# A change to a kernel

A Trainium2 kernel in raw Bass. Each change is traced through the code before it is run; then its result is given, and at the end why.

## The inputs

From the reference program:

~~~python
D_MODEL = 1024
BATCH = 1
SEQ = 256
DEPTH = 1
DEC_BATCH = 8
DEC_SEQ = 1
PAST_LEN = 2048
PAGE_SIZE = 128
GLA_HEADS = 4
GLA_KEY_WIDTH = D_MODEL // 2
GLA_VAL_WIDTH = D_MODEL
GLA_DK = GLA_KEY_WIDTH // GLA_HEADS
GLA_DV = GLA_VAL_WIDTH // GLA_HEADS
GLA_GATE_RANK = 16
GLA_GATE_TAU = 16.0
GLA_CHUNK = 64
RG_WIDTH = D_MODEL
RG_BLOCKS = 8
RG_BLOCK_W = RG_WIDTH // RG_BLOCKS
CONV_W = 4
RG_C = 8.0
N_BRANCH = 2
N_IN = 2 * GLA_KEY_WIDTH + 2 * GLA_VAL_WIDTH + GLA_GATE_RANK + RG_WIDTH + N_BRANCH * D_MODEL
N_EXPERTS = 32
TOP_K = 4
D_EXPERT = D_MODEL
SWIGLU_LIMIT = 7.0
SWIGLU_ALPHA = 1.702
MOE_BLOCK = 128
DEEPNORM_ALPHA = (2.0 * DEPTH) ** 0.25
DEEPNORM_BETA = (8.0 * DEPTH) ** -0.25
LN_EPS = 1e-5
kernel_name = 'gla_rglru_moe_deepnorm_step'
~~~

The reference program's inputs, by name, type and shape:

~~~text
x_prompt: float32 [1, 256, 1024]
x_sample: float32 [8, 1, 1024]
state_gla: float32 [1, 8, 4, 128, 256]
state_rglru: float32 [1, 8, 1024]
state_conv: float32 [1, 8, 3, 1024]
ln1_g: float32 [1, 1024]
ln1_b: float32 [1, 1024]
w_in: float32 [1, 1024, 6160]
gla_w_a2: float32 [1, 16, 512]
gla_b_a: float32 [1, 512]
gla_norm_g: float32 [1, 1024]
rg_conv_w: float32 [1, 4, 1024]
rg_conv_b: float32 [1, 1024]
rg_w_a: float32 [1, 8, 128, 128]
rg_b_a: float32 [1, 1024]
rg_w_x: float32 [1, 8, 128, 128]
rg_b_x: float32 [1, 1024]
rg_lambda: float32 [1, 1024]
b_merge: float32 [1, 2048]
w_branch: float32 [1, 2, 1024, 1024]
w_o: float32 [1, 1024, 1024]
ln2_g: float32 [1, 1024]
ln2_b: float32 [1, 1024]
router_w: float32 [1, 1024, 32]
router_b: float32 [1, 32]
moe_w_gu: float32 [1, 32, 1024, 2048]
moe_b_gu: float32 [1, 32, 2048]
moe_w_down: float32 [1, 32, 1024, 1024]
moe_b_down: float32 [1, 32, 1024]
~~~

## The kernel

This version passes the check below. Parts that the changes do not touch are left out, as marked.

~~~python
from contextlib import ExitStack
import concourse.bass as bass
from concourse import mybir
F32 = mybir.dt.float32
BF16 = mybir.dt.bfloat16
F32R = mybir.dt.float32r
I32 = mybir.dt.int32
ALU = mybir.AluOpType
ACT = mybir.ActivationFunctionType
AX_X = mybir.AxisListType.X
P = 128
D = 1024
NB = D // P
SEQ, DEC = 256, 8
T = SEQ + DEC
H, DK, DV = 4, 128, 256
CH = 64
NCH = SEQ // CH
RANK = 16
CW = 4
CIN = CW - 1 + SEQ + DEC * CW
COUT = CIN - (CW - 1)
E = 32
SPLITS = 3
CAP = 64
PAIRS = E // 2
PASSES = -(-T // CAP)
F = D
ALPHA = 2.0 ** 0.25
EPS = 1e-5
LIMIT, SWISH = 7.0, 1.702
TILES = [(0, P), (P, P), (2 * P, DEC)]
NT = len(TILES)
FAR = 4096.0
WCOL = 256
SLOT = NB * T
PACK = {}
# ... lines 38 to 43 left out
NPACK = _at
OUT_CONVP, OUT_CONVS, OUT_HP, OUT_HS = 0, 24, 24 + 192, 24 + 192 + 8
NOUT = OUT_HS + NB * DEC
def mixer_jobs():
    jobs = [f"xr{n}" for n in range(NB)] + ["low"]
    jobs += [f"k{n}" for n in range(H)]
    for n in range(NB):
        jobs += [f"r{n}", f"i{n}"]
    jobs += [f"q{n}" for n in range(H)] + [f"v{n}" for n in range(NB)]
    jobs += [f"z{n}" for n in range(H)] + [f"g{n}" for n in range(NB)]
    jobs += [f"vt{t}{s}" for t in range(NT) for s in range(2)] + [f"kt{t}" for t in range(NT)] + ["sc"]
    jobs += [f"m{n}" for n in range(2 * NB)] + [f"b1{n}" for n in range(NB)]
    jobs += ["od0", "od1"] + [f"ot{n}" for n in range(NB)] + [f"b0{n}" for n in range(NB)]
    jobs += [f"wo{n}" for n in range(6)] + [f"yt{t}0" for t in range(NT)]
    jobs += [f"wo{n}" for n in range(6, NB)] + [f"yt{t}1" for t in range(NT)]
    jobs += [f"xt{n}" for n in range(4)] + [f"xt{n}" for n in range(4, NB)] + ["lg", "rk"]
    return jobs
def build(nc, xT, w_in, w_branch, w_o, gla_w_a2, rg_w_a, rg_w_x, state_gla, pack, b_gu, ln1_g, ln1_b, ln2_g, ln2_b,
          router_b, w_gu, w_down, b_down, y_prompt, y_sample, gla_prompt, gla_sample, small):
    jobs = mixer_jobs()
# ... lines 64 to 68 left out
    tiles = []
    def add_tiles(name, matrix, col, blocks):
        for b in range(0, blocks, 2):
            tiles.append((name, b, matrix, col + b * P))
# ... lines 73 to 79 left out
    add_tiles("b0", w_branch[0, 0], 0, NB)
# ... lines 81 to 83 left out
    NSPLIT = len(split_jobs)
    split_of = {n: p for p, n in enumerate(split_jobs)}
    with ExitStack() as ctx:
        def sb(name, shape, dt=F32):
            return ctx.enter_context(nc.sbuf_tensor(name, shape, dt))
        def ps(name, shape):
            return ctx.enter_context(nc.psum_tensor(name, shape, F32))
        def sem(name):
            return ctx.enter_context(nc.semaphore(name))
# ... lines 93 to 97 left out
        dstate = [gu_w[:, 5 + i // 2, (i % 2) * D:(i % 2 + 1) * D] for i in range(4)]
        x_in = sb("x_in", [P, NB, T])
        WB = NB * P
# ... lines 101 to 107 left out
        def slot(i, first=0, size=SLOT):
            return arena[:, i * SLOT + first:i * SLOT + first + size]
        def blocks(ap, n):
            return ap.rearrange("p (n t) -> p n t", n=n)
        HALF = H * T
# ... lines 113 to 122 left out
        qT = blocks(slot(8, HALF, HALF), H)
# ... lines 124 to 136 left out
        otok = slot(8, 0, NT * D).rearrange("p (t n) -> p t n", t=NT)
# ... lines 138 to 149 left out
        HF = F // 2
# ... lines 151 to 161 left out
        b3 = slot(1, 1024, F).bitcast(BF16)[0:3 * E, :]
        braw = gu_w[0:3 * E, 4, :]
        y2 = slot(0, 0, NT * D).rearrange("p (t n) -> p t n", t=NT)
        consts = sb("consts", [P, NPACK])
        def con(name):
            a, w = PACK[name]
            return consts[:, a:a + w]
# ... lines 169 to 171 left out
        before = sb("before", [P, P])
        ones = sb("ones", [P, P])
        causal = sb("causal", [P, CH])
        keep = sb("keep", [P, T])
# ... lines 176 to 179 left out
        rb = sb("rb", [P, E])
        Sg = sb("Sg", [P, H, DV])
        km = slot(9, 1088, 2 * H * DK)[0:DEC, :].rearrange("p (a n) -> p a n", a=2)
        rest = [ytok[:, 0, :], ytok[:, 1, :], Sg[:, :, :].rearrange("p h v -> p (h v)")]
        ebl = sb("ebl", [P, H, NCH])
        ebd = sb("ebd", [P, H, DEC])
        qd = sb("qd", [P, H, DEC])
        odT = sb("odT", [P, NB, DEC])
        sp_ = sb("sp_", [P, 5, NB])
        st = sb("st", [P, NT, H, 6])
        mv = sb("mv", [P, NT, H, 2])
        rs = sb("rs", [P, 2, NT * H])
        st1 = sb("st1", [P, NT, 2, 6])
        mv1 = sb("mv1", [P, NT, 2])
# ... lines 194 to 208 left out
        NRX = (PASSES + 1) * E
# ... lines 210 to 218 left out
        ob = ps("ob", [P, 2, 512])
        GATE, UP, DOWN, ACTT = (pool4[:, i, :] for i in range(4))
        GATH, SCAT, SCAT2 = ub, ob, ub
        last_bank = [ub[:, 0, :], ub[:, 1, :], ob[:, 1, :], pool4[:, 2, :], pool4[:, 3, :], ob[:, 0, :]]
        tile_in = [sem(f"tile_in{i}") for i in range(4)]
        filled = [sem(f"filled{i}") for i in range(4)]
        drained = [sem(f"drained{i}") for i in range(4)]
        x_hi, x_lo, w_hi, w_lo_first, w_lo = (sem(n) for n in ("x_hi", "x_lo", "w_hi", "w_lo_first", "w_lo"))
        x_again = sem("x_again")
        x_landed, pack_in, low_in, a2_in, gate_in = (sem(n) for n in ("x_landed", "pack_in", "low_in", "a2_in", "gate_in"))
        ln_in, ln2_in, rb_in, bdn_in = (sem(n) for n in ("ln_in", "ln2_in", "rb_in", "bdn_in"))
        dst_in = [sem(f"dst_in{i}") for i in range(4)]
        dst_out = [sem(f"dst_out{i}") for i in range(4)]
        stored = sem("stored")
        stored_early = sem("stored_early")
        pool_c = sem("pool_c")
# ... lines 235 to 240 left out
        km_done, d_full, d_done, od_full, od_sb = (sem(n) for n in ("km_done", "d_full", "d_done", "od_full", "od_sb"))
# ... lines 242 to 248 left out
        braw_in, b3_step, oh_ready = sem("braw_in"), sem("b3_step"), sem("oh_ready")
# ... lines 250 to 261 left out
        def bank(name):
            return pool4[:, job[name] % 4, :]
        def open_job(eng, name):
            i = job[name]
            if i >= 4:
                eng.wait_ge(drained[i % 4], i // 4)
        def wait_filled(eng, name):
            eng.wait_ge(filled[job[name] % 4], job[name] // 4 + 1)
        def wait_drained(eng, name):
            eng.wait_ge(drained[job[name] % 4], job[name] // 4 + 1)
        fl = lambda name: filled[job[name] % 4]
        dr = lambda name: drained[job[name] % 4]
        def raw_block(p):
            i, half = tile_of[split_jobs[p]]
            return ring[:, i % 4, :, half * P:(half + 1) * P]
        def wait_raw(eng, p):
            i = tile_of[split_jobs[p]][0]
            eng.wait_ge(tile_in[i % 4], 16 * (i // 4 + 1))
        class Steps:
            def __init__(self, eng, s):
                self.eng, self.s, self.n, self.base = eng, s, 0, 0
            def done(self, ins):
                ins.then_inc(self.s, 1)
                self.n += 1
            def settle(self):
                self.eng.wait_ge(self.s, self.base + self.n)
        def moe_loops(eng, body):
            with eng.Fori(0, PAIRS) as pair:
                body(pair, pair)
            eng.wait_ge(flag_done, 1)
            over = eng.value_load(flag[0:1, 0:1], min_val=0, max_val=1)
            with eng.If(over == 1):
                with eng.Fori(1, PASSES) as turn:
                    with eng.Fori(0, PAIRS) as pair:
                        body(turn * PAIRS + pair, pair)
        block = ctx.enter_context(nc.Block())
        @block.sync
        def _(sp):
            sp.dma_start(x_raw, xT).then_inc(x_landed, 16)
            for i, (name, b, matrix, col) in enumerate(tiles):
                if i >= 4:
                    former = tiles[i - 4]
                    wait_filled(sp, f"{former[0]}{former[1] + 1}")
                sp.dma_start(ring[:, i % 4, :, :],
                             matrix[:, col:col + WCOL].rearrange("(k p) n -> p k n", p=P)).then_inc(tile_in[i % 4], 16)
                if i == 0:
                    sp.dma_start(consts[:, :], pack).then_inc(pack_in, 16)
                    sp.dma_start(low_w[:, :, :], w_in[0, :, low0:low0 + RANK].rearrange("(k p) n -> p k n", p=P)
                                 ).then_inc(low_in, 16)
                    sp.dma_start(a2[:, :], gla_w_a2[0]).then_inc(a2_in, 16)
                if name == "b1" and b == NB - 2:
                    wait_filled(sp, f"m{2 * NB - 1}")
                    sp.dma_start(x_in[:, :, :], xT).then_inc(x_again, 16)
                if i == 2:
                    for part in range(3):
                        sp.dma_start(braw[part * E:(part + 1) * E, :], b_gu[0]).then_inc(braw_in, 16)
                if i == 1:
                    sp.dma_start(gate_w[:, 0, :, :], rg_w_a[0].rearrange("n c d -> c n d")).then_inc(gate_in, 16)
                    sp.dma_start(gate_w[:, 1, :, :], rg_w_x[0].rearrange("n c d -> c n d")).then_inc(gate_in, 16)
            sp.wait_ge(b3_step, 5)
            for i in range(4):
                sp.wait_ge(dst_out[i], 32)
            def body(it, pair):
                for j in range(2):
                    n = it * 2 + j
                    for k in range(NB):
                        sp.wait_ge(gu_used, n * NB + k + 1)
                        sp.dma_start(gu_w[:, k, :], w_gu[0, bass.ds(pair * 2 + j, 1), k * P:(k + 1) * P, :]
                                     .rearrange("e p n -> (e p) n")).then_inc(gu_in[k], 16)
                    for k in range(NB):
                        sp.wait_ge(dn_used, n * NB + k + 1)
                        sp.dma_start(dn_w[:, k, :], w_down[0, bass.ds(pair * 2 + j, 1), k * P:(k + 1) * P, :]
                                     .rearrange("e p n -> (e p) n")).then_inc(dn_in[k], 16)
            moe_loops(sp, body)
            for t, (first, rows) in enumerate(TILES):
                sp.wait_ge(y2_done, t + 1)
                dst = y_prompt[0, first:first + rows, :] if t < 2 else y_sample.rearrange("b s d -> (b s) d")
                sp.dma_start(dst, y2[0:rows, t, :]).then_inc(stored, 16)
            sp.wait_ge(stored, 16 * NT)
        @block.gpsimd
        def _(pool):
            g = nc.gpsimd
            g.memset(ident[:, :], 0.0).then_inc(pool_c, 1)
            g.memset(ones[:, :], 1.0).then_inc(pool_c, 1)
            g.memset(keep[:, :], 1.0).then_inc(pool_c, 1)
            g.iota(iota[:, :], pattern=[[1, CAP]], base=0, channel_multiplier=0,
                   allow_small_or_imprecise_dtypes=True).then_inc(pool_c, 1)
            pool.wait_ge(pool_c, 4)
            g.affine_select(out=ident[:, :], in_=ident[:, :], compare_op=ALU.not_equal, fill=1.0, base=0,
                            pattern=[[-1, P]], channel_multiplier=1).then_inc(pool_c, 1)
            g.affine_select(out=before[:, :], in_=ones[:, :], compare_op=ALU.is_gt, fill=0.0, base=0,
                            pattern=[[1, P]], channel_multiplier=-1).then_inc(pool_c, 1)
            for c in range(2):
                pool.wait_ge(pool_c, 6 + c)
                g.affine_select(out=causal[c * CH:(c + 1) * CH, :], in_=ones[c * CH:(c + 1) * CH, 0:CH],
                                compare_op=ALU.is_ge, fill=0.0, base=0, pattern=[[1, CH]],
                                channel_multiplier=-1).then_inc(pool_c, 1)
            pool.wait_ge(pool_c, 8)
            g.memset(keep[:, 0:SEQ:CH], 0.0).then_inc(pool_c, 1)
            g.memset(keep[:, SEQ:T], 0.0).then_inc(pool_c, 1)
            for part in range(3):
                pool.wait_ge(pool_c, 10 + part)
                g.iota(which[part * E:(part + 1) * E, :], pattern=[[0, CAP]], base=0, channel_multiplier=1,
                       allow_small_or_imprecise_dtypes=True).then_inc(pool_c, 1)
            pool.wait_ge(pool_c, 13)
            g.iota(eid[:, 0:E], pattern=[[1, E]], base=0, channel_multiplier=0,
                   allow_small_or_imprecise_dtypes=True).then_inc(pool_c, 1)
            pool.wait_ge(pool_c, 14)
            g.memset(eid[:, E:E + 1], 0.0).then_inc(pool_c, 1)
            def low_part(p):
                pool.wait_ge(w_hi, p + 1)
                if p > 2:
                    pool.wait_ge(w_lo, p - 2)
                g.tensor_tensor(wl[p % SPLITS][:, :, :], raw_block(p), wh[p % SPLITS][:, :, :], ALU.subtract
                                ).then_inc(w_lo, 1)
            BIASED = 15
            for p in range(2, BIASED):
                low_part(p)
            pool.wait_ge(w_lo, BIASED - 2)
            pool.wait_ge(braw_in, 48)
            def bias_part(part):
                r = slice(0, (3 - part) * E)
                if part:
                    g.tensor_tensor(braw[r, :], braw[r, :], b3[r, :], ALU.subtract).then_inc(b3_step, 1)
                    pool.wait_ge(b3_step, 2 * part)
                g.tensor_copy(b3[r, :], braw[r, :]).then_inc(b3_step, 1)
                pool.wait_ge(b3_step, 2 * part + 1)
            pool.wait_ge(pool_c, 15)
            bias_part(0)
            for p in range(BIASED, NSPLIT - NB - 4):
                low_part(p)
                if p == NSPLIT - 2 * NB + 2:
                    pool.wait_ge(w_lo, p - 1)
                    bias_part(1)
                    bias_part(2)
            for b in range(DEC):
                i = b % 4
                if b >= 4:
                    pool.wait_ge(d_done, b - 3)
                    pool.wait_ge(od_full, b - 3)
                    pool.dma_start(gla_sample[0, b - 4].rearrange("h p v -> p h v"),
                                   dstate[i].rearrange("p (h v) -> p h v", h=H)).then_inc(dst_out[i], 16)
                    low_part(NSPLIT - NB + b)
                    pool.wait_ge(dst_out[i], 16)
                pool.dma_start(dstate[i].rearrange("p (h v) -> p h v", h=H),
                               state_gla[0, b].rearrange("h p v -> p h v")).then_inc(dst_in[i], 16)
                if b == 3:
                    pool.dma_start(rb[:, :], router_b.partition_broadcast(P).rearrange("p a e -> p (a e)")).then_inc(rb_in, 16)
                    for p in range(NSPLIT - NB - 4, NSPLIT - NB + 4):
                        low_part(p)
            for b in range(4, DEC):
                pool.wait_ge(d_done, b + 1)
                pool.wait_ge(od_full, b + 1)
                pool.dma_start(gla_sample[0, b].rearrange("h p v -> p h v"),
                               dstate[b % 4].rearrange("p (h v) -> p h v", h=H)).then_inc(dst_out[b % 4], 16)
            pool.wait_ge(s_done, NCH * H)
            pool.dma_start(gla_prompt[0, 0].rearrange("h p v -> p h v"), Sg[:, :, :]).then_inc(stored_early, 16)
# ... lines 419 to 421 left out
            wait_filled(pool, "b16")
            pool.dma_start(ln1[:, 0, :], ln1_g.partition_broadcast(P).rearrange("p a e -> p (a e)")).then_inc(ln_in, 16)
            pool.dma_start(ln1[:, 1, :], ln1_b.partition_broadcast(P).rearrange("p a e -> p (a e)")).then_inc(ln_in, 16)
            wait_drained(pool, "b07")
            pool.dma_start(ln2[:, 0, :], ln2_g.partition_broadcast(P).rearrange("p a e -> p (a e)")).then_inc(ln2_in, 16)
            pool.dma_start(ln2[:, 1, :], ln2_b.partition_broadcast(P).rearrange("p a e -> p (a e)")).then_inc(ln2_in, 16)
            wait_drained(pool, "wo7")
            g.memset(eo, 0.0).then_inc(eo_zero, 1)
# ... lines 430 to 439 left out
            for i, t in enumerate((2, 0, 1)):
                rows = TILES[t][1]
                y = rest[t][0:rows, :]
                if t == 2:
                    pool.wait_ge(xp_hi, 2)
                    g.tensor_tensor(y, x1[0:rows, t, :], xparts[t][0][0:rows, :], ALU.subtract).then_inc(xp_r1_small, 1)
                else:
                    pool.wait_ge(xp_r2, i)
# ... lines 448 to 452 left out
        def _(pe):
            mm = nc.tensor.matmul
            def project(name, rhs):
                i, half = tile_of[name]
                pe.wait_ge(tile_in[i % 4], 16 * (i // 4 + 1))
                open_job(pe, name)
                for k in range(NB):
                    last = mm(bank(name)[:, 0:T], ring[:, i % 4, k, half * P:(half + 1) * P], rhs[:, k, :],
                              start=(k == 0), stop=(k == NB - 1))
                last.then_inc(fl(name), 1)
            def project_x(name):
                p = split_of[name]
                pe.wait_ge(w_hi, p + 1)
                pe.wait_ge(*((w_lo_first, p + 1) if p < 2 else (w_lo, p - 1)))
                open_job(pe, name)
                h, l = wh[p % SPLITS], wl[p % SPLITS]
                for k in range(NB):
                    if p == 0:
                        pe.wait_ge(x_lo, k + 1)
                    for w, x in ((h, xh[:, k, :]), (h, xl[k]), (l, xh[:, k, :])):
                        last = mm(bank(name)[:, 0:T], w[:, k, :], x, start=(k == 0 and w is h and x is not xl[k]),
                                  stop=(k == NB - 1 and w is l))
                last.then_inc(fl(name), 1)
            def turn(name, pieces):
                open_job(pe, name)
                for out, in_ in pieces:
                    rows = in_.shape[0]
                    last = nc.tensor.transpose(out, in_, ident[0:rows, 0:rows])
                last.then_inc(fl(name), 1)
# ... lines 482 to 557 left out
            for b in range(DEC):
                pe.wait_ge(km_done, b + 1)
                pe.wait_ge(s_done, NCH * H)
                if b:
                    pe.wait_ge(d_done, b)
                for h in range(H):
                    last = mm(ub[:, h // 2, (h % 2) * DV:(h % 2 + 1) * DV], km[:, b % 2, h * DK:(h + 1) * DK],
                              vtok[0:DEC, 2, h * DV:(h + 1) * DV], start=True, stop=True)
                last.then_inc(d_full, 1)
                project_x(f"m{NB + b}")
                pe.wait_ge(d_done, b + 1)
                for n in range(NB):
                    h, col = n // 2, (n % 2) * P
                    last = mm(ob[:, 0, n * DEC + b:n * DEC + b + 1],
                              dstate[b % 4][:, h * DV + col:h * DV + col + P], qd[:, h, b:b + 1],
                              start=(b == 0 and n == 0), stop=True, skip_group_check=True)
                last.then_inc(od_full, 1)
            pe.wait_ge(od_full, DEC)
            pe.sem_inc(gu_used, NB)
            pe.wait_ge(rg_done, 2)
            for n in range(NB):
                project(f"b1{n}", hs)
            pe.wait_ge(od_sb, 1)
            for s in range(2):
                name = f"od{s}"
                turn(name, [(bank(name)[0:DEC, c * P:(c + 1) * P], odT[:, 4 * s + c, :]) for c in range(4)])
            pe.wait_ge(o_norm, NT)
            for n in range(NB):
                name = f"ot{n}"
                turn(name, [(bank(name)[:, first:first + rows], otok[0:rows, t, n * P:(n + 1) * P])
                            for t, (first, rows) in enumerate(TILES)])
            for n in range(NB):
                wait_drained(pe, f"ot{n}")
            for n in range(NB):
                project(f"b0{n}", oT)
            for n in range(NB):
                wait_drained(pe, f"b0{n}")
            for s in range(2):
                for n in (range(6), range(6, NB))[s]:
# ... lines 597 to 607 left out
            def logits(k):
                wait_drained(pe, f"xt{k}")
                return mm(ob[0:E, 0, 0:T], router_w[:, k, :], x1T[:, k, :], start=(k == 0), stop=(k == NB - 1))
# ... lines 611 to 631 left out
            def gather():
                for n in range(NB):
                    for t in range(NT):
                        for part in range(3):
                            last = mm(GATH[:, n // 4, n % 4 * P:(n % 4 + 1) * P], xparts[t][part][:, n * P:(n + 1) * P],
                                      pick[:, t, :], start=(t == 0 and part == 0), stop=(t == NT - 1 and part == 2))
                last.then_inc(gath_done, 1)
            def turn_weights(done):
                for t, (first, rows) in enumerate(TILES):
                    last = nc.tensor.transpose(SCAT[:, 0, first:first + rows], wpick[0:rows, t, :],
                                               ident[0:rows, 0:rows])
                last.then_inc(done, 1)
# ... lines 644 to 648 left out
            def body(it, pair):
                for j in range(2):
                    n = it * 2 + j
                    if j == 0:
                        pe.wait_ge(xg_ready, it + 1)
                    pe.wait_ge(gu_read, n + 1)
                    pe.wait_ge(oh_ready, n + 1)
                    quarters = [((GATE, UP)[f // 2][f % 2 * CAP:(f % 2 + 1) * CAP, :], slice(f * HF, (f + 1) * HF))
                                for f in range(4)]
                    for out, cols in quarters:
                        mm(out, oh[:, :], b3[:, cols], start=True, stop=False)
                    for k in range(NB):
                        pe.wait_ge(gu_in[k], n * 16 + 16)
                        for out, cols in quarters:
                            last = mm(out, xg[:, k, j * CAP:(j + 1) * CAP], gu_w[:, k, cols],
                                      start=False, stop=(k == NB - 1))
                        last.then_inc(gu_used, 1)
                    if j == 0:
                        pe.wait_ge(wpicked, it + 1)
                        pe.wait_ge(scat_read, it * 5 + 1)
                        turn_weights(scat_done)
                        pe.wait_ge(eo_ready, n + 1)
                        for d in range(4):
                            pe.wait_ge(scat_read, it * 5 + 2 + max(d - 1, 0))
                            for x in range(2):
                                last = mm((SCAT, SCAT2)[d % 2][:, x, 0:T], eo[:, (2 * d + x) * P:(2 * d + x + 1) * P],
                                          swT, start=True, stop=True)
                            last.then_inc(scat_done, 1)
                    else:
                        pe.wait_ge(picked, it + 2)
                        pe.wait_ge(scat_read, it * 5 + 6)
                        gather()
                    pe.wait_ge(act_ready, n + 1)
                    for c in range(4):
                        last = nc.tensor.transpose(ACTT[:, c * P:(c + 1) * P], act_s[:, c * P:(c + 1) * P], ident[:, :])
                    last.then_inc(act_tr, 1)
                    pe.wait_ge(actt_ready, n + 1)
                    pe.wait_ge(eo_ready, n + 1)
                    for k in range(NB):
                        pe.wait_ge(dn_in[k], n * 16 + 16)
                        for s in range(2):
                            last = mm(DOWN[s * CAP:(s + 1) * CAP, :], act_t[:, k % 4, k // 4 * CAP:(k // 4 + 1) * CAP],
                                      dn_w[:, k, s * HF:(s + 1) * HF], start=(k == 0), stop=(k == NB - 1))
                        last.then_inc(dn_used, 1)
# ... lines 693 to 712 left out
        def _(sc):
            me = Steps(sc, act)
            a = nc.scalar.activation
            def high_part(p):
                if p >= NSPLIT:
                    return
                if p >= SPLITS:
                    wait_filled(sc, split_jobs[p - SPLITS])
                wait_raw(sc, p)
                nc.scalar.copy(wh[p % SPLITS][:, :, :], raw_block(p)).then_inc(w_hi, 1)
            def after(name):
                high_part(split_of[name] + SPLITS)
# ... lines 725 to 782 left out
            sc.wait_ge(b_done, 2)
            a(zb[:, :, 0:SEQ], zb[:, :, 0:SEQ], ACT.Exp, scale=-1.0 / 16).then_inc(b_exp, 1)
            for n in range(NB):
                wait_filled(sc, f"g{n}")
                a(gT[:, n, :], bank(f"g{n}")[:, 0:T], ACT.Sigmoid).then_inc(gsig, 1)
                after(f"g{n}")
            for t, (first, rows) in enumerate(TILES):
                for s in range(2):
                    name = f"vt{t}{s}"
                    wait_filled(sc, name)
                    nc.scalar.copy(vtok[0:rows, t, s * 512:(s + 1) * 512], bank(name)[0:rows, :]).then_inc(dr(name), 1)
            def merge_gate(n):
                wait_filled(sc, f"m{n}")
                dst = mgla[:, n, :] if n < NB else mrg[:, n - NB, :]
                a(dst, bank(f"m{n}")[:, 0:T], ACT.Sigmoid, bias=con("b_merge")[:, n:n + 1]).then_inc(dr(f"m{n}"), 1)
                after(f"m{n}")
            sc.wait_ge(gla_in, 5)
            for name in ("kt0", "kt1", "kt2"):
                wait_filled(sc, name)
            for c in range(NCH):
                if c % 2 == 1:
                    sc.wait_ge(o_full, c + 1)
                    nc.scalar.copy(otok[:, c // 2, :], ob[:, :, :].rearrange("p a n -> p (a n)")).then_inc(o_read, 1)
                merge_gate(2 * c)
                merge_gate(2 * c + 1)
            for b in range(DEC):
                merge_gate(NB + b)
            sc.wait_ge(od_full, DEC)
            nc.scalar.copy(odT[:, :, :].rearrange("p n b -> p (n b)"), ob[:, 0, 0:NB * DEC]).then_inc(od_sb, 1)
            sc.wait_ge(o_var, 1)
            a(rs[:, 0, 0:2 * H], rs[:, 0, 0:2 * H], ACT.Sqrt).then_inc(o_std, 1)
            for s in range(2):
                wait_filled(sc, f"od{s}")
                nc.scalar.copy(otok[0:DEC, 2, s * 512:(s + 1) * 512], bank(f"od{s}")[0:DEC, :]).then_inc(dr(f"od{s}"), 1)
            sc.wait_ge(o_var, 2)
            a(rs[0:DEC, 0, 2 * H:3 * H], rs[0:DEC, 0, 2 * H:3 * H], ACT.Sqrt).then_inc(o_std, 1)
            for n in range(NB):
                wait_filled(sc, f"ot{n}")
            for s in range(2):
                for t, (first, rows) in enumerate(TILES):
                    name = f"yt{t}{s}"
                    wait_filled(sc, name)
                    nc.scalar.copy(ytok[0:rows, t, s * 512:(s + 1) * 512], bank(name)[0:rows, :]).then_inc(dr(name), 1)
            sc.wait_ge(y_var, 1)
            a(rs1[:, 0, :], rs1[:, 0, :], ACT.Sqrt).then_inc(y_std, 1)
            def x1_hi(t):
                rows = TILES[t][1]
                if t == 2:
                    sc.wait_ge(x1_small, 2)
                    sc.wait_ge(xp_zero, 3)
                else:
                    sc.wait_ge(x1_done, t + 1)
                nc.scalar.copy(xparts[t][0][0:rows, :], x1[0:rows, t, :]).then_inc(xp_hi, 1)
            def x1_mid(t):
                rows = TILES[t][1]
                if t == 2:
                    sc.wait_ge(xp_r1_small, 1)
                else:
                    sc.wait_ge(xp_r1, t + 1)
                nc.scalar.copy(xparts[t][1][0:rows, :], rest[t][0:rows, :]).then_inc(xp_mid, 1)
            for n in range(NB):
                wait_filled(sc, f"xt{n}")
                a(x1T[:, n, :], bank(f"xt{n}")[:, 0:T], ACT.Identity, bias=con("ln1_b")[:, n:n + 1],
                  scale=con("ln1_g")[:, n:n + 1]).then_inc(dr(f"xt{n}"), 1)
                if n in (4, 5, 6):
                    x1_hi({4: 0, 5: 2, 6: 1}[n])
# ... lines 849 to 863 left out
            def body(it, pair):
                for j in range(2):
                    n = it * 2 + j
                    sc.wait_ge(gclip, n + 1)
                    a(sbuf_, gbuf, ACT.Sigmoid, scale=SWISH).then_inc(sig_done, 1)
                    sc.wait_ge(act_tr, n + 1)
                    nc.scalar.copy(act_t, ACTT.rearrange("p (c s) -> p c s", c=4)).then_inc(actt_ready, 1)
                    if j == 1:
                        sc.wait_ge(gath_done, it + 2)
                        nc.scalar.copy(xg, GATH[:, :, :].rearrange("p a n -> p (a n)").rearrange("p (n c) -> p n c", n=NB)
                                       ).then_inc(xg_ready, 1)
                    sc.wait_ge(dn_used, n * NB + 2 * NB)
                    sc.wait_ge(scat_done, it * 5 + 5)
                    for s in range(2):
                        last = nc.scalar.copy(eo[j * CAP:(j + 1) * CAP, s * HF:(s + 1) * HF],
                                              DOWN[s * CAP:(s + 1) * CAP, :])
                    last.then_inc(eo_ready, 1)
# ... lines 881 to 886 left out
        def _(v):
            me = Steps(v, dve)
            V = nc.vector
# ... lines 890 to 952 left out
            V.tensor_copy(outs[:, OUT_HP:OUT_HS].rearrange("p (n f) -> p n f", f=1), hs[:, :, SEQ - 1:SEQ]
                          ).then_inc(small_done, 1)
            V.tensor_copy(blocks(outs[:, OUT_HS:NOUT], NB), hs[:, :, SEQ:T]).then_inc(small_done, 1)
            v.wait_ge(small_done, 4)
            V.memset(mx[:, :, :], 0.0).then_inc(rg_done, 1)
            V.memset(lg[:, :, :], 0.0).then_inc(rg_done, 1)
            for h in range(H):
                v.wait_ge(z_abs, h + 1)
                ts(za[:, h, :], bank(f"z{h}")[:, 0:T], con("b_a")[:, h:h + 1], 0.0, ALU.add, ALU.min
                   ).then_inc(dr(f"z{h}"), 1)
            for h in range(H):
                wait_drained(v, f"z{h}")
            v.wait_ge(z_ln, 2)
            me.done(tt(za, za, zb, ALU.subtract))
            me.settle()
            v.wait_ge(pool_c, 10)
            for h in range(H):
                me.done(V.tensor_tensor_scan(bc[:, h, :], keep[:, :], za[:, h, :], 0.0, ALU.mult, ALU.add))
# ... lines 971 to 974 left out
            tt(zb[:, :, 0:SEQ].rearrange("p h (c t) -> p h c t", c=NCH), bcc,
               ebl[:, :, :].unsqueeze(3).to_broadcast([P, H, NCH, CH]), ALU.subtract).then_inc(b_done, 1)
            v.wait_ge(b_exp, 2)
            tt(qe, qT, eb, ALU.mult).then_inc(gla_in, 1)
            tt(ke, kT, enb, ALU.mult).then_inc(gla_in, 1)
            v.wait_ge(b_exp, 3)
            tt(kd[:, :, 0:SEQ], kT[:, :, 0:SEQ], zb[:, :, 0:SEQ], ALU.mult).then_inc(gla_in, 1)
            V.tensor_copy(kd[:, :, SEQ:T], kT[:, :, SEQ:T]).then_inc(gla_in, 1)
            v.wait_ge(b_done, 2)
            me.done(V.tensor_copy(ebl[:, :, :], eb[:, :, CH - 1:SEQ:CH]))
            me.done(V.tensor_copy(qd[:, :, :], qT[:, :, SEQ:T]))
            V.tensor_copy(ebd[:, :, :], eb[:, :, SEQ:T]).then_inc(gla_in, 1)
            for n in range(NB):
                v.wait_ge(gsig, n + 1)
                stt(gT[:, n, :], bank(f"g{n}")[:, 0:T], con("norm_g")[:, n:n + 1], gT[:, n, :], ALU.mult, ALU.mult
                    ).then_inc(dr(f"g{n}"), 1)
            for t, (first, rows) in enumerate(TILES):
                name = f"kt{t}"
                wait_filled(v, name)
                V.tensor_copy(kdt[0:rows, t, :], bank(name)[0:rows, :]).then_inc(dr(name), 1)
            wait_filled(v, "sc")
            tt(scs, bank("sc").rearrange("p (g t) -> p g t", t=CH),
               causal[:, :].unsqueeze(1).to_broadcast([P, 8, CH]), ALU.mult).then_inc(dr("sc"), 1)
            wait_drained(v, "kt2")
            def k_row(b):
                ts(km[:, b % 2, :], kdt[0:DEC, 2, :], ident[0:DEC, b:b + 1], None, ALU.mult).then_inc(km_done, 1)
# ... lines 1001 to 1017 left out
            def norm_stats(tiles_):
                for t in tiles_:
                    rows = TILES[t][1]
                    for h in range(H):
                        me.done(V.bn_stats(st[0:rows, t, h, :], otok[0:rows, t, h * DV:(h + 1) * DV]))
                me.settle()
                for t in tiles_:
                    rows = TILES[t][1]
                    for h in range(H):
                        me.done(V.bn_aggr(mv[0:rows, t, h, :], st[0:rows, t, h, :]))
                me.settle()
                a, b, rows = tiles_[0], tiles_[-1] + 1, TILES[tiles_[0]][1]
                ts(rs[0:rows, 0, a * H:b * H].rearrange("p (t h) -> p t h", h=H), mv[0:rows, a:b, :, 1], EPS, None, ALU.add
                   ).then_inc(o_var, 1)
            for b in range(DEC):
                v.wait_ge(dst_in[b % 4], 16 * (b // 4 + 1))
                v.wait_ge(d_full, b + 1)
                for h in range(H):
                    sl = dstate[b % 4][:, h * DV:(h + 1) * DV]
                    last = stt(sl, sl, ebd[:, h, b:b + 1], ub[:, h // 2, (h % 2) * DV:(h % 2 + 1) * DV], ALU.mult, ALU.add)
                last.then_inc(d_done, 1)
                if b + 2 < DEC:
                    k_row(b + 2)
            v.wait_ge(o_read, 2)
            norm_stats([0, 1])
            def normalise(t):
                rows = TILES[t][1]
                for h in range(H):
                    o = otok[0:rows, t, h * DV:(h + 1) * DV]
                    last = ts(o, o, mv[0:rows, t, h, 0:1], rs[0:rows, 1, t * H + h:t * H + h + 1], ALU.subtract, ALU.mult)
                last.then_inc(o_norm, 1)
# ... lines 1049 to 1051 left out
            normalise(0)
            normalise(1)
            for n in range(NB):
                wait_filled(v, f"b1{n}")
                wait_drained(v, f"m{NB + n}")
                tt(merged[:, n, :], bank(f"b1{n}")[:, 0:T], mrg[:, n, :], ALU.mult).then_inc(dr(f"b1{n}"), 1)
            for s in range(2):
                wait_drained(v, f"od{s}")
            norm_stats([2])
            v.wait_ge(o_std, 2)
            me.done(V.reciprocal(rs[0:DEC, 1, 2 * H:3 * H], rs[0:DEC, 0, 2 * H:3 * H]))
            me.settle()
            normalise(2)
            for n in range(NB):
                wait_drained(v, f"g{n}")
            for n in range(NB):
                wait_filled(v, f"ot{n}")
                tt(oT[:, n, :], bank(f"ot{n}")[:, 0:T], gT[:, n, :], ALU.mult).then_inc(dr(f"ot{n}"), 1)
            for n in range(NB):
                wait_drained(v, f"m{n}")
                wait_drained(v, f"b1{n}")
            for n in range(NB):
                wait_filled(v, f"b0{n}")
                me.done(tt(mgla[:, n, :], bank(f"b0{n}")[:, 0:T], mgla[:, n, :], ALU.mult))
                me.settle()
                tt(merged[:, n, :], merged[:, n, :], mgla[:, n, :], ALU.add).then_inc(dr(f"b0{n}"), 1)
            v.wait_ge(x_again, 16)
            for n in range(NB):
                wait_filled(v, f"wo{n}")
                stt(yT[:, n, :], x_in[:, n, :], ALPHA, bank(f"wo{n}")[:, 0:T], ALU.mult, ALU.add).then_inc(dr(f"wo{n}"), 1)
                if n in (1, 3):
                    V.memset(xparts[2][n // 2], 0.0).then_inc(xp_zero, 1)
# ... lines 1084 to 1145 left out
            v.wait_ge(sel_done, 4)
            tt(ex[:, :, :], lg[:, :, :], mx[:, :, 0:1].to_broadcast([P, NT, E]), ALU.subtract).then_inc(lg_done, 1)
            me.done(ts(eq[:, :, :], sel[:, :, :], -FAR, FAR, ALU.mult, ALU.add))
            me.settle()
            wait_filled(v, "rk")
            me.done(tt(rankx[:, :, 0:E], eq[:, :, :], bank("rk")[:, 0:NT * E].rearrange("p (t e) -> p t e", e=E), ALU.add))
            V.reduce_max(red[:, 0, 0:1], bank("rk")[:, NT * E:(NT + 1) * E], AX_X).then_inc(dr("rk"), 1)
            me.settle()
            iota4 = iota[:, :].unsqueeze(1).unsqueeze(1).to_broadcast([P, NT, 2, CAP])
            def choose(first):
                tt(pick.rearrange("p t (j c) -> p t j c", j=2), iota4,
                   rankx[:, :, first].unsqueeze(3).to_broadcast([P, NT, 2, CAP]), ALU.is_equal).then_inc(picked, 1)
            wait_drained(v, "rk")
            choose(slice(0, 2))
            V.memset(rs[0:1, 1, 0:1], 0.0).then_inc(gu_read, 1)
            V.memset(rs[0:1, 1, 1:2], 0.0).then_inc(scat_read, 1)
            v.wait_ge(pool_c, 15)
            def one_hot(first):
                ts(oh[:, :], which[:, :], eid[:, first], None, ALU.is_equal).then_inc(oh_ready, 1)
            v.wait_ge(b3_step, 5)
            one_hot(slice(0, 1))
            v.wait_ge(ex_done, 1)
            me.done(tt(ex[:, :, :], ex[:, :, :], sel[:, :, :], ALU.mult))
            me.settle()
            me.done(V.reduce_sum(red[:, 1, :], ex[:, :, :], AX_X))
            me.done(V.memset(wpick[:, :, :], 0.0))
# ... lines 1172 to 1184 left out
            def body(it, pair):
                me.n, me.base = 0, it * STEP + base
                for j in range(2):
                    n = it * 2 + j
                    e = pair * 2 + j
                    v.wait_ge(gu_used, n * NB + 2 * NB)
                    ts(gbuf, GATE, LIMIT, None, ALU.min).then_inc(gclip, 1)
                    ts(ubuf, UP, LIMIT, -LIMIT, ALU.min, ALU.max).then_inc(gu_read, 1)
                    one_hot(bass.ds(e + 1, 1))
                    if j == 0:
                        v.wait_ge(scat_done, it * 5 + 1)
                        V.tensor_copy(swT, SCAT[:, 0, 0:T]).then_inc(scat_read, 1)
                    v.wait_ge(gclip, n + 1)
                    v.wait_ge(gu_read, n + 2)
                    me.done(stt(tbuf, ubuf, 1.0, gbuf, ALU.add, ALU.mult))
                    me.settle()
                    v.wait_ge(sig_done, n + 1)
                    tt(act_s, tbuf, sbuf_, ALU.mult).then_inc(act_ready, 1)
                    if j == 0:
                        v.wait_ge(scat_read, it * 5 + 2)
                        for d in range(4):
                            v.wait_ge(scat_done, it * 5 + 2 + d)
                            y = yacc[:, 2 * d:2 * d + 2, :]
                            tt(y, y, (SCAT, SCAT2)[d % 2][:, :, 0:T], ALU.add).then_inc(scat_read, 1)
                        tt(wpick.rearrange("p t (j c) -> p t j c", j=2), pick.rearrange("p t (j c) -> p t j c", j=2),
                           wtx[:, :, bass.ds(pair * 2, 2)].unsqueeze(3).to_broadcast([P, NT, 2, CAP]), ALU.mult
                           ).then_inc(wpicked, 1)
                        v.wait_ge(wpicked, it + 2)
                        v.wait_ge(gath_done, it + 1)
                        choose(bass.ds(it * 2 + 2, 2))
                assert me.n == STEP, me.n
            STEP = 2
# ... lines 1217 to 1236 left out
            def finish(t):
                rows = TILES[t][1]
                y = y2[0:rows, t, :]
                me.done(stt(y, y, mv1[0:rows, t, 0:1], ln2[0:rows, 0, :], ALU.subtract, ALU.mult))
                v.wait_ge(y2_std, t + 1)
                me.done(V.reciprocal(rs1[0:rows, 1, t:t + 1], rs1[0:rows, 0, t:t + 1]))
                me.settle()
                stt(y, y, rs1[0:rows, 1, t:t + 1], ln2[0:rows, 1, :], ALU.mult, ALU.add).then_inc(y2_done, 1)
# ... lines 1245 to 1259 left out
_NAMES = ("xT", "w_in", "w_branch", "w_o", "gla_w_a2", "rg_w_a", "rg_w_x", "state_gla", "pack", "moe_b_gu", "ln1_g", "ln1_b",
          "ln2_g", "ln2_b", "router_b", "moe_w_gu", "moe_w_down", "moe_b_down")
_OUTS = (("y_prompt", (1, SEQ, D)), ("y_sample", (DEC, 1, D)), ("gla_prompt", (1, 1, H, DK, DV)),
         ("gla_sample", (1, DEC, H, DK, DV)), ("small", (P, NOUT)))
def kernel(**inputs):
# ... lines 1265 to 1268 left out
    def channels(a):
        a = np.moveaxis(a, -1, 0)
        a = a.reshape((-1, P) + a.shape[1:])
        return np.moveaxis(a, 1, 0)
# ... lines 1273 to 1286 left out
    for name in _NAMES:
        a = np.ascontiguousarray(x[name])
        arrays[f"in_{name}"] = a
        args.append(nc.dram_tensor(f"in_{name}", a.shape, mybir.dt.from_np(a.dtype), kind="ExternalInput").ap())
    for name, shape in _OUTS:
        args.append(nc.dram_tensor(f"out_{name}", shape, F32, kind="ExternalOutput").ap())
# ... lines 1293 to 1295 left out
    def rows(a, inner):
        a = a.reshape((P, NB) + inner)
        return np.moveaxis(a, (1, 0), (-2, -1)).reshape(inner + (D,))
# ... lines 1299 to 1305 left out
~~~

## The check

Each version is built for the chip and then run in the instruction-level simulator with its race detector on. The run must end, and the outputs must be finite and agree with the reference within bounds. A version can fail by a data race, a semaphore race, a deadlock, NaN or inf, wrong values, a read of memory that it has not written, or a refusal by the build. The simulator fills memory that was never written with NaN and refuses most reads of bytes that still belong to an earlier tile.

## Change 1, to the kernel above

~~~diff
--- before.py
+++ after.py
@@ -53,7 +53,7 @@
     jobs += [f"z{n}" for n in range(H)] + [f"g{n}" for n in range(NB)]
     jobs += [f"vt{t}{s}" for t in range(NT) for s in range(2)] + [f"kt{t}" for t in range(NT)] + ["sc"]
     jobs += [f"m{n}" for n in range(2 * NB)] + [f"b1{n}" for n in range(NB)]
-    jobs += ["od0", "od1"] + [f"ot{n}" for n in range(NB)] + [f"b0{n}" for n in range(NB)]
+    jobs += [f"ot{n}" for n in range(NB)] + [f"b0{n}" for n in range(NB)]
     jobs += [f"wo{n}" for n in range(6)] + [f"yt{t}0" for t in range(NT)]
     jobs += [f"wo{n}" for n in range(6, NB)] + [f"yt{t}1" for t in range(NT)]
     jobs += [f"xt{n}" for n in range(4)] + [f"xt{n}" for n in range(4, NB)] + ["lg", "rk"]
@@ -183,8 +183,7 @@
         rest = [ytok[:, 0, :], ytok[:, 1, :], Sg[:, :, :].rearrange("p h v -> p (h v)")]
         ebl = sb("ebl", [P, H, NCH])
         ebd = sb("ebd", [P, H, DEC])
-        qd = sb("qd", [P, H, DEC])
-        odT = sb("odT", [P, NB, DEC])
+        qd = keep[:, 0:H * DEC * DEC].rearrange("p (h b c) -> p h b c", h=H, b=DEC)
         sp_ = sb("sp_", [P, 5, NB])
         st = sb("st", [P, NT, H, 6])
         mv = sb("mv", [P, NT, H, 2])
@@ -224,6 +223,7 @@
         filled = [sem(f"filled{i}") for i in range(4)]
         drained = [sem(f"drained{i}") for i in range(4)]
         x_hi, x_lo, w_hi, w_lo_first, w_lo = (sem(n) for n in ("x_hi", "x_lo", "w_hi", "w_lo_first", "w_lo"))
+        b_rest = sem("b_rest")
         x_again = sem("x_again")
         x_landed, pack_in, low_in, a2_in, gate_in = (sem(n) for n in ("x_landed", "pack_in", "low_in", "a2_in", "gate_in"))
         ln_in, ln2_in, rb_in, bdn_in = (sem(n) for n in ("ln_in", "ln2_in", "rb_in", "bdn_in"))
@@ -374,41 +374,24 @@
                     pool.wait_ge(w_lo, p - 2)
                 g.tensor_tensor(wl[p % SPLITS][:, :, :], raw_block(p), wh[p % SPLITS][:, :, :], ALU.subtract
                                 ).then_inc(w_lo, 1)
-            BIASED = 15
-            for p in range(2, BIASED):
+            for b in range(4):
+                pool.dma_start(dstate[b].rearrange("p (h v) -> p h v", h=H),
+                               state_gla[0, b].rearrange("h p v -> p h v")).then_inc(dst_in[b], 16)
+            pool.wait_ge(pool_c, 15)
+            for p in range(2, NSPLIT - NB + 4):
                 low_part(p)
-            pool.wait_ge(w_lo, BIASED - 2)
-            pool.wait_ge(braw_in, 48)
-            def bias_part(part):
-                r = slice(0, (3 - part) * E)
-                if part:
-                    g.tensor_tensor(braw[r, :], braw[r, :], b3[r, :], ALU.subtract).then_inc(b3_step, 1)
-                    pool.wait_ge(b3_step, 2 * part)
-                g.tensor_copy(b3[r, :], braw[r, :]).then_inc(b3_step, 1)
-                pool.wait_ge(b3_step, 2 * part + 1)
-            pool.wait_ge(pool_c, 15)
-            bias_part(0)
-            for p in range(BIASED, NSPLIT - NB - 4):
-                low_part(p)
-                if p == NSPLIT - 2 * NB + 2:
-                    pool.wait_ge(w_lo, p - 1)
-                    bias_part(1)
-                    bias_part(2)
-            for b in range(DEC):
+                if p == NB:
+                    pool.dma_start(rb[:, :], router_b.partition_broadcast(P).rearrange("p a e -> p (a e)")).then_inc(rb_in, 16)
+            for b in range(4, DEC):
                 i = b % 4
-                if b >= 4:
-                    pool.wait_ge(d_done, b - 3)
-                    pool.wait_ge(od_full, b - 3)
-                    pool.dma_start(gla_sample[0, b - 4].rearrange("h p v -> p h v"),
-                                   dstate[i].rearrange("p (h v) -> p h v", h=H)).then_inc(dst_out[i], 16)
-                    low_part(NSPLIT - NB + b)
-                    pool.wait_ge(dst_out[i], 16)
+                pool.wait_ge(d_done, b - 3)
+                pool.wait_ge(od_full, b - 3)
+                pool.dma_start(gla_sample[0, b - 4].rearrange("h p v -> p h v"),
+                               dstate[i].rearrange("p (h v) -> p h v", h=H)).then_inc(dst_out[i], 16)
+                low_part(NSPLIT - NB + b)
+                pool.wait_ge(dst_out[i], 16)
                 pool.dma_start(dstate[i].rearrange("p (h v) -> p h v", h=H),
                                state_gla[0, b].rearrange("h p v -> p h v")).then_inc(dst_in[i], 16)
-                if b == 3:
-                    pool.dma_start(rb[:, :], router_b.partition_broadcast(P).rearrange("p a e -> p (a e)")).then_inc(rb_in, 16)
-                    for p in range(NSPLIT - NB - 4, NSPLIT - NB + 4):
-                        low_part(p)
             for b in range(4, DEC):
                 pool.wait_ge(d_done, b + 1)
                 pool.wait_ge(od_full, b + 1)
@@ -566,21 +549,16 @@
                 last.then_inc(d_full, 1)
                 project_x(f"m{NB + b}")
                 pe.wait_ge(d_done, b + 1)
-                for n in range(NB):
-                    h, col = n // 2, (n % 2) * P
-                    last = mm(ob[:, 0, n * DEC + b:n * DEC + b + 1],
-                              dstate[b % 4][:, h * DV + col:h * DV + col + P], qd[:, h, b:b + 1],
-                              start=(b == 0 and n == 0), stop=True, skip_group_check=True)
+                for h in range(H):
+                    last = mm(ob[0:DEC, h // 2, (h % 2) * DV:(h % 2 + 1) * DV], qd[:, h, b, :],
+                              dstate[b % 4][:, h * DV:(h + 1) * DV], start=(b == 0 and h % 2 == 0), stop=True,
+                              skip_group_check=True)
                 last.then_inc(od_full, 1)
             pe.wait_ge(od_full, DEC)
             pe.sem_inc(gu_used, NB)
             pe.wait_ge(rg_done, 2)
             for n in range(NB):
                 project(f"b1{n}", hs)
-            pe.wait_ge(od_sb, 1)
-            for s in range(2):
-                name = f"od{s}"
-                turn(name, [(bank(name)[0:DEC, c * P:(c + 1) * P], odT[:, 4 * s + c, :]) for c in range(4)])
             pe.wait_ge(o_norm, NT)
             for n in range(NB):
                 name = f"ot{n}"
@@ -805,15 +783,17 @@
                     nc.scalar.copy(otok[:, c // 2, :], ob[:, :, :].rearrange("p a n -> p (a n)")).then_inc(o_read, 1)
                 merge_gate(2 * c)
                 merge_gate(2 * c + 1)
+            sc.wait_ge(braw_in, 48)
             for b in range(DEC):
                 merge_gate(NB + b)
+                if b < 3:
+                    sc.wait_ge(*((pool_c, 15), (b_rest, 1), (b_rest, 2))[b])
+                    r = slice(0, (3 - b) * E)
+                    nc.scalar.copy(b3[r, :], braw[r, :]).then_inc(b3_step, 1)
             sc.wait_ge(od_full, DEC)
-            nc.scalar.copy(odT[:, :, :].rearrange("p n b -> p (n b)"), ob[:, 0, 0:NB * DEC]).then_inc(od_sb, 1)
+            nc.scalar.copy(otok[0:DEC, 2, :], ob[0:DEC, :, :].rearrange("p a n -> p (a n)")).then_inc(od_sb, 1)
             sc.wait_ge(o_var, 1)
             a(rs[:, 0, 0:2 * H], rs[:, 0, 0:2 * H], ACT.Sqrt).then_inc(o_std, 1)
-            for s in range(2):
-                wait_filled(sc, f"od{s}")
-                nc.scalar.copy(otok[0:DEC, 2, s * 512:(s + 1) * 512], bank(f"od{s}")[0:DEC, :]).then_inc(dr(f"od{s}"), 1)
             sc.wait_ge(o_var, 2)
             a(rs[0:DEC, 0, 2 * H:3 * H], rs[0:DEC, 0, 2 * H:3 * H], ACT.Sqrt).then_inc(o_std, 1)
             for n in range(NB):
@@ -982,7 +962,10 @@
             V.tensor_copy(kd[:, :, SEQ:T], kT[:, :, SEQ:T]).then_inc(gla_in, 1)
             v.wait_ge(b_done, 2)
             me.done(V.tensor_copy(ebl[:, :, :], eb[:, :, CH - 1:SEQ:CH]))
-            me.done(V.tensor_copy(qd[:, :, :], qT[:, :, SEQ:T]))
+            me.done(V.memset(qd, 0.0))
+            me.settle()
+            me.done(V.tensor_copy(keep[:, 0:H * DEC * DEC].rearrange("p (h c) -> p h c", h=H)[:, :, 0:DEC * DEC:DEC + 1],
+                                  qT[:, :, SEQ:T]))
             V.tensor_copy(ebd[:, :, :], eb[:, :, SEQ:T]).then_inc(gla_in, 1)
             for n in range(NB):
                 v.wait_ge(gsig, n + 1)
@@ -1036,6 +1019,10 @@
                     sl = dstate[b % 4][:, h * DV:(h + 1) * DV]
                     last = stt(sl, sl, ebd[:, h, b:b + 1], ub[:, h // 2, (h % 2) * DV:(h % 2 + 1) * DV], ALU.mult, ALU.add)
                 last.then_inc(d_done, 1)
+                if b in (1, 2):
+                    v.wait_ge(b3_step, b)
+                    r = slice(0, (3 - b) * E)
+                    tt(braw[r, :], braw[r, :], b3[r, :], ALU.subtract).then_inc(b_rest, 1)
                 if b + 2 < DEC:
                     k_row(b + 2)
             v.wait_ge(o_read, 2)
@@ -1055,8 +1042,7 @@
                 wait_filled(v, f"b1{n}")
                 wait_drained(v, f"m{NB + n}")
                 tt(merged[:, n, :], bank(f"b1{n}")[:, 0:T], mrg[:, n, :], ALU.mult).then_inc(dr(f"b1{n}"), 1)
-            for s in range(2):
-                wait_drained(v, f"od{s}")
+            v.wait_ge(od_sb, 1)
             norm_stats([2])
             v.wait_ge(o_std, 2)
             me.done(V.reciprocal(rs[0:DEC, 1, 2 * H:3 * H], rs[0:DEC, 0, 2 * H:3 * H]))
~~~

### Trace

1. Hunks in order.
   - `mixer_jobs` loses `od0`, `od1`, so every later job index falls by 2 and its `pool4` bank shifts by two.
   - `qd` becomes a view of `keep`, shape [128, 4, 8, 8]. `odT` goes.
   - New semaphore `b_rest`.
   - Pool: the first four `dstate` loads move to the front, `bias_part` is removed, the `low_part` ranges are merged, and the `rb` load moves to `p == NB`.
   - PE: decode outputs go into `ob[0:DEC, ...]`, both banks. The `od` transposes and `wait_ge(od_sb, 1)` are removed.
   - ACT: three copies into `b3` incrementing `b3_step`, and one copy of `ob` into `otok[0:DEC, 2, :]`.
   - DVE: `qd` is zeroed and its diagonal filled. Two subtractions on `braw` increment `b_rest`. The `od` drained waits become `od_sb`.

2. Job list. `bank`, `open_job`, `fl` and `dr` all derive from `job[name]`, so fills and drains stay paired. `ot0` takes the bank of `b14` and opens after that job is drained. DVE drains all `b1` jobs before it waits for `od_sb`, and ACT raises `od_sb` without needing any `b1` job. No cycle arises there, and no printed line still names `od0` or `od1`.

3. `qd` inside `keep`. `keep` is [128, 264] and the view takes 4·8·8 = 256 columns, so it fits. Does anything still need the old contents? The printed reader is the `tensor_tensor_scan`, earlier on the same DVE queue. Its result also feeds the exponentials behind `v.wait_ge(b_exp, 2)`, which is passed before the memset. Pool's writes to `keep` are covered by `v.wait_ge(pool_c, 10)`. Readers in the omitted DVE lines cannot be excluded.

4. The diagonal. Within each head `0:64:9` gives 0, 9, ..., 63, eight entries, matching `qT[:, :, SEQ:T]` of [128, 4, 8]. Flat index b·8+c equals 9b exactly when c = b. `me.settle()` stands between the memset and the copy, so the copy's write is ordered after the memset's. One more `done` raises `me.n` by one, and settles count relative to it; the `base` used by the expert loop is set in omitted lines.

5. Decode matmuls. The stationary operand `qd[:, h, b, :]` is [128, 8], the moving operand is [128, 256], and the output is 8 by 256 fp32, half a bank. At b=0: h=0 starts bank 0 and writes columns 0–255; h=1 without start finds clear bits in 256–511 and overwrites; h=2 starts bank 1; h=3 overwrites. At b=1..7 every product accumulates, and only row b is nonzero. That follows the PSUM page of the Trainium skill: `first_mm` clears the bits of a whole bank per quadrant, and a clear bit means overwrite. Values come out right for finite states.

6. Is the prompt's last copy out of `ob` finished before these writes? That copy reads both banks in one ACT instruction and raises `o_read` to 2. The PE wait on `o_read` would be in the omitted lines 482–557. Bank 1 is a new target here, but its reader is the same instruction that reads bank 0, so any wait that protects bank 0 protects bank 1. The printed lines decide no more than that.

7. `otok[0:DEC, 2, :]`. ACT waits `od_full` at 8 and copies 1024 columns from two banks. `otok` tile 2 spans arena columns 2048–3071 of slot 8 onward, over the tail of `qT` at 2048–2111. The last printed reads of `qT` are the `qd` copy and the earlier multiplies, before `gla_in` 5, which ACT has already awaited. Other tenants of slot 9's first 960 columns are in omitted lines. DVE reads tile 2 after `v.wait_ge(od_sb, 1)`. PE's removed `od_sb` wait is replaced by `o_norm` at 3, since `normalise(2)` follows that DVE wait. `logits` therefore cannot overwrite `ob` too early.

8. Pool's `low_part` coverage. The merged loop runs 2..NSPLIT-5, then b=4..7 gives NSPLIT-4..NSPLIT-1. All indices are covered once. `dst_in[i]` reaches 16 and then 32, matching DVE's `16 * (b // 4 + 1)`. The early `dstate` loads write `gu_w` rows 5 and 6; whether some omitted name shares those rows at the start is not visible.

9. The bias split. ACT at b=0 waits `pool_c` 15 and copies rows 0–95, so `b3_step` = 1. DVE at b=1 waits `b3_step` 1, subtracts rows 0–63, so `b_rest` = 1. ACT at b=1 waits for that and copies 0–63, so `b3_step` = 2. DVE at b=2 waits 2, subtracts 0–31, so `b_rest` = 2. ACT at b=2 copies 0–31, so `b3_step` = 3. Rows 64–95, 32–63 and 0–31 hold the high, middle and low parts as before. `sc.wait_ge(braw_in, 48)` covers all three loads. Both in-place inputs start at partition 0.

10. Can this exchange block? DVE at b=1 needs ACT past `merge_gate(8)`, which needs `m8` filled; PE fills `m8` after `d_full` 1. ACT at b=1 needs DVE past `d_done` 2, which needs `d_full` 2, issued before `m9`. Trip b=2 has the same shape. The exchange itself completes.

11. Who else waits on `b3_step`? The removed `bias_part` incremented it once for part 0 and twice each for parts 1 and 2: 1 + 2 + 2 = 5. The two subtractions now increment `b_rest` instead, so the printed increments total 3. Yet the sync engine still has `sp.wait_ge(b3_step, 5)` before `dst_out` and the expert weight loads, and DVE still has `v.wait_ge(b3_step, 5)` before `one_hot(slice(0, 1))`. Neither line is in a hunk. Could an omitted line supply the other two? The old exact thresholds `2 * part` and `2 * part + 1` were met by Pool's own five increments, so nothing suggests another source, and the diff adds none.

12. Consequence. `b3_step` stops at 3. The sync queue never issues a `gu_w` or `dn_w` load of the expert loop. DVE never raises `oh_ready`, so PE stops at `pe.wait_ge(oh_ready, n + 1)` in `body`. ACT stops at `gclip` there. `y2_done` never comes and the run cannot end.

13. Weighing. The unmet wait for 5 is certain on every schedule. The possible faults, an early `dstate` load over an omitted tenant of `gu_w` or an unseen tenant under `otok`, have no printed line showing them. The forecast is a hang at the two `b3_step` waits, with the mixer otherwise computing correct values.

Verdict before the run: it deadlocks (chance of passing: 3 in 100).

### Result

The version deadlocked.

~~~text
DeadlockException: Deadlock detected!
simulate(): machine quiescent with 27 timeline(s) still parked — deadlock:
  core 0 I-142: parked on SemWait { wait: SyncWait { sync_type: semaphore, id: 193, ant_name: Some("b3_step"), wait_mode: sem_ge_imm, wait_value: Some(5), wait_reg: None }, receive_overhead_ns: 0 }
  core 0 I-2989: parked on SemWait { wait: SyncWait { sync_type: semaphore, id: 194, ant_name: Some("oh_ready"), wait_mode: sem_ge_reg, wait_value: None, wait_reg: Some("PE_tmp_2985") }, receive_overhead_ns: 29 }
  core 0 I-4056: parked on SemWait { wait: SyncWait { sync_type: semaphore, id: 217, ant_name: Some("gclip"), wait_mode: sem_ge_reg, wait_value: None, wait_reg: Some("Activation_tmp_4053") }, receive_overhead_ns: 8 }
  core 0 I-4736: parked on SemWait { wait: SyncWait { sync_type: semaphore, id: 193, ant_name: Some("b3_step"), wait_mode: sem_ge_imm, wait_value: Some(5), wait_reg: None }, receive_overhead_ns: 7 }
[cut]
~~~

## Trying a fix

Step 11 found this fault: `b3_step` now ends at 3, while the message parks I-142 and I-4736 on a value of 5, and the `oh_ready` and `gclip` waits are the stalls of step 12. Both printed thresholds must become 3, the third copy's count.

~~~diff
--- before.py
+++ after.py
@@ -319,5 +319,5 @@
                     sp.dma_start(gate_w[:, 0, :, :], rg_w_a[0].rearrange("n c d -> c n d")).then_inc(gate_in, 16)
                     sp.dma_start(gate_w[:, 1, :, :], rg_w_x[0].rearrange("n c d -> c n d")).then_inc(gate_in, 16)
-            sp.wait_ge(b3_step, 5)
+            sp.wait_ge(b3_step, 3)
             for i in range(4):
                 sp.wait_ge(dst_out[i], 32)
@@ -1149,5 +1149,5 @@
             def one_hot(first):
                 ts(oh[:, :], which[:, :], eid[:, first], None, ALU.is_equal).then_inc(oh_ready, 1)
-            v.wait_ge(b3_step, 5)
+            v.wait_ge(b3_step, 3)
             one_hot(slice(0, 1))
             v.wait_ge(ex_done, 1)
~~~

The third ACT copy raises `b3_step` to 3 only after `b_rest` reaches 2, so a wait for 3 covers all copies and both subtractions. Both `braw` and `b3` are then safe for the expert loop, and both queues proceed. The remaining risk is a fault that the hang hid: a step count in the left-out setup of `base`, or wrong values from an unseen tenant of the arena. The mixer's end was reached without another report, which makes a pass likely. Chance of passing: 88 in 100.

The patched version passed the check.

The run confirms that both waits on `b3_step` can be met with 3 and that the outputs agree with the reference; the patched version was not run on a chip. The patch cures the fault, adds no order beyond what the change needs, and gives up no overlap and no part of the change. No run tested either hunk alone. The forecast's risks about `base` and the arena rested on left-out lines; neither showed.

## Why change 1 failed

A wait for at least a count is met only when the increments add up to its value, and every increment of `b3_step` adds 1; the code and the message bear this out. Before the change, the five increments of `bias_part` met both waits for 5, and the last of them came from the final copy into `b3`. The new last increment again comes from the final copy, which the `b_rest` chain puts after both subtractions. A chip would hang too (not run): the Trainium skill's page on hangs lists an unsatisfiable semaphore wait as a usual cause.

The trace in hindsight. The forecast of a hang was right. Steps 11 and 12 decided it, and both hold. Recounted: `qd` takes 256 of 264 columns, the diagonal step is 9, `b_rest` reaches 2, `b3_step` 3. The doubt in step 11 about another source of `b3_step` is settled by the message: both waits for 5 stayed unmet. The patched version keeps the early `dstate` loads and the new `otok` copy, so the doubts of steps 7 and 8 raised no fault in its run. Steps 3, 6, 7 and 8 leaned partly on left-out lines.

To carry over. When work moves between engines and some of its increments go to a new semaphore, recount every increment left on the old one and compare the total with each wait on it, those outside the edited lines included.
